# A change to a kernel

A Trainium2 kernel in raw Bass. Each change is traced through the code before it is run; then its result is given, and at the end why.

## The inputs

From the reference program:

~~~python
D_MODEL = 1024
BATCH = 1
SEQ = 512
DEPTH = 2
GRID_W = 64
CHUNK = 128
Q_BLOCK = 128
D_A = D_MODEL // 2
H_A = 8
HD_A = D_A // H_A
D_B = D_MODEL // 2
HEAD_DIM = 64
H_B = D_B // HEAD_DIM
KV_HEADS = 2
Q_PER_KV = H_B // KV_HEADS
D_KV = KV_HEADS * HEAD_DIM
ROPE_AXIS_DIM = HEAD_DIM // 2
ROPE_THETA = 10000.0
EPS = 1e-6
SPLITS = (D_A, D_A, D_A, D_B, D_KV, D_KV, D_B)
D_IN = sum(SPLITS)
D_MIX = D_A + D_B
DEPTH_2 = 1
N_META = 16
BLOCK = 128
PAD = BLOCK - N_META
SB_HEADS = 8
SB_WIDTH = SB_HEADS * HEAD_DIM
SWA_Q_HEADS = 16
SWA_KV_HEADS = 2
SWA_GROUP = SWA_Q_HEADS // SWA_KV_HEADS
SWA_WIDTH = SWA_Q_HEADS * HEAD_DIM
SWA_KV_WIDTH = SWA_KV_HEADS * HEAD_DIM
WINDOW = 128
RMS_EPS = 1e-6
SPLITS_2 = (SB_WIDTH, SB_WIDTH, SB_WIDTH, SWA_WIDTH, SWA_KV_WIDTH, SWA_KV_WIDTH, SB_WIDTH, SWA_WIDTH, D_MODEL, D_MODEL)
IN_COLS = sum(SPLITS_2)
_drawn_inputs = setup_inputs
def setup_inputs(seed=0):
    out = dict(first_inputs(seed))
    for name, value in second_inputs(seed + 1).items():
        if name != "x":
            out[name + "_2"] = value
    return out
def setup_inputs(seed=0):
    import zlib
    import numpy as np
    out = dict(_drawn_inputs(seed))
    spreads = {}
    factors = {'ln_a_b': 3.499,
     'q_norm_g': 8.0,
     'k_norm_g': 8.0,
     'meta_tokens_2': 4.277,
     'norm_gain_2': 8.0,
     'attn_sinks_2': 8.0,
     'final_norm_gain_2': 2.711}
    for name, (base, spread) in spreads.items():
        noise = np.random.default_rng([zlib.crc32(name.encode()), seed]).standard_normal(out[name].shape)
        drawn = base * np.exp(spread * noise) if base else spread * noise
        out[name] = __import__('jax').numpy.asarray(drawn.astype(out[name].dtype))
    for name, factor in factors.items():
        out[name] = (out[name] * factor).astype(out[name].dtype)
    return out
~~~

## The kernel

This version passes the check below. Parts that the changes do not touch are left out, as marked.

~~~python
import numpy as np
import concourse.bass as bass
from concourse import mybir
from contextlib import ExitStack
F32 = mybir.dt.float32
F32R = mybir.dt.float32r
ALU = mybir.AluOpType
ACT = mybir.ActivationFunctionType
AX = mybir.AxisListType
I32 = mybir.dt.int32
P = 128
SEQ, D = 512, 1024
NT, KT = SEQ // P, D // P
# ... lines 14 to 17 left out
DEPTH = 2
# ... lines 19 to 25 left out
SLABS = len(IN_SLABS) + OUT_SLABS
UNITS_BY_SLAB = [6, 8, 12, 16, 20, 22, 24, 26, 28, 30, 31, 32, 36, 40, 47, 48]
UNITS = 48
CREDIT = 5
FIRST_UNITS = [(0, 0), (0, 1), (1, 0), (1, 1), (0, 2), (0, 3), (1, 2), (1, 3)]
TILE_UNITS = [3, 4, 7, 8]
# ... lines 32 to 37 stand in the diff
META = 16
SB_Q, SB_K, SB_V, SW_Q, SW_K, SB_Z, SW_Z, G_SB, G_SW = 0, 512, 1024, 1536, 2560, 2816, 3328, 4352, 5376
HALF_K2 = (0, 1, 9, 10, 11, 12, 33, 34, 35, 36)
SLABS2 = [("w_in_2", SB_V, 8), ("w_in_2", SB_V + 256, 8)]
SLABS2 += [("w_in_2", SB_K, 8), ("w_in_2", SB_Q, 8), ("w_in_2", SB_Z, 8)]
SLABS2 += [("w_in_2", SB_K + 256, 8), ("w_in_2", SB_Q + 256, 8), ("w_in_2", SB_Z + 256, 8)]
SLABS2 += [("w_in_2", SW_K, 8)]
SLABS2 += [("w_in_2", SW_Q + 256 * i, 8) for i in range(4)] + [("w_in_2", SW_Z + 256 * i, 8) for i in range(4)]
SLABS2 += [("w_in_2", G_SB, 8), ("w_in_2", G_SW, 8), ("w_in_2", G_SB + 256, 8)]
SLABS2 += [("w_branch_sb_2", 0, 4), ("w_branch_swa_2", 0, 8)]
for i in range(1, 4):
    SLABS2 += [("w_in_2", G_SB + 256 * i, 8)] * (i > 1)
    SLABS2 += [("w_in_2", G_SW + 256 * i, 8), ("w_branch_sb_2", 256 * i, 4), ("w_branch_swa_2", 256 * i, 8)]
SLABS2 += [("w_out_2", 256 * i, 8) for i in range(4)]
# ... lines 52 to 55 left out
QK_SLAB = [3, 2, 3, 2, 6, 5, 6, 5]
QK_BANK = [4, 5, 6, 7, 5, 1, 5, 1]
GATE_UNIT = [16, 17, 23, 24]
# ... lines 59 to 65 stand in the diff
GATE_ENDS = [2, 5, 8, 11, 14]
GATE_SLAB_HI, GATE_SLAB_LOW = [3, 4, 6, 7], [4, 5, 7, 8]
BRANCH_HI, BRANCH_LOW = [9, 10], [12, 13]
Z_AT = [0, 512, 1024, 896]
# ... lines 70 to 77 left out
def build(nc, a, out):
    with ExitStack() as ctx:
        names = {}
        def sem(name):
            names[name] = ctx.enter_context(nc.semaphore(name))
            return names[name]
        at = [(nc.sbuf_base + 63) // 64 * 64]
        def sb(name, shape, dt=F32, offset=None):
            size = 4 * int(np.prod(shape[1:]))
            size = (size + 31) // 32 * 32
            if offset is None:
                offset = at[0]
                at[0] += size
                assert at[0] <= nc.sbuf_usable_end, (name, at[0], nc.sbuf_usable_end)
            t = nc.alloc_sbuf_tensor_at(name, shape, dt, offset=offset)
            return t
        def pad():
            at[0] += (origin - at[0]) % 512
        def region(size):
            at[0] += size
            assert at[0] <= nc.sbuf_usable_end, (at[0], nc.sbuf_usable_end)
            return at[0] - size
        KB = 1024
        ident = sb("ident", [P, P])
        origin = at[0]
# ... lines 103 to 111 stand in the diff
        fold = sb("fold", [P, 64])
        pad()
        row_gain = sb("row_gain", [P, D])
        r_gain = at[0]
        qk_gain = sb("qk_gain", [P, 2, HD])
        at[0] = r_gain + 2048
        r_sbias = at[0]
        sbias = sb("sbias", [P, 4, P])
        r_rope = at[0]
        rope = sb("rope", [P, 2, NT, HD])
        small = sb("small", [P, 256])
        base2 = at[0]
        r_y = region(16 * KB)
# ... lines 125 to 144 left out
        t1 = sb("t1", [P, SEQ], F32, r_z)
        t2 = sb("t2", [P, SEQ], F32, r_z + 2 * KB)
# ... lines 147 to 156 left out
        at[0] = base2
        r_ysb = at[0]
        ysb = sb("ysb", [P, 2, 4, SEQ], F32R)
        consts_r = sb("consts_r", [P, CONSTS - 8], F32R)
        small2 = sb("small2", [P, 256], F32, r_gain)
        rope_m = sb("rope_m", [META, 2, HD], F32, r_gain + KB)
        sink = sb("sink", [P, 16], F32, r_gain + 3 * KB // 2)
        sb_start = at[0]
# ... lines 165 to 177 left out
        sp_ = sb("sp", [P, 2, Z_ALL])
# ... lines 179 to 182 left out
        at[0] = sb_start
# ... lines 184 to 195 left out
        tok_start = at[0]
        tokw = sb("tokw", [P, NT, 1280])
        at[0] = tok_start
        pw = sb("pw", [P, 4, 2, 256])
        pwt = sb("pwt", [P, 2, 2, SEQ], F32R)
        assert at[0] <= tok_start + 20 * KB
        tz = sb("tz", [P, 2, SEQ], F32, tok_start + 20 * KB)
        tg = sb("tg", [P, 4, SEQ])
# ... lines 204 to 214 stand in the diff
            return tz[:, c % 2, :]
        def stick_bank(h, b):
            return 4 * (h % 2) + b
# ... lines 218 to 246 left out
        def wide(ap):
            return ap.rearrange("p (k a) n -> p k (a n)", a=2)
# ... lines 249 to 265 left out
        ps = ctx.enter_context(nc.psum_tensor("ps", [P, 8, SEQ], F32))
        O_BANK, T_BANK, F_BANK = 3, 4, 6
        x_loaded = [sem(f"x_loaded{t}") for t in range(NT)]
# ... lines 269 to 273 left out
        w_loaded = [sem(f"w_loaded{i}") for i in range(RING)]
# ... lines 275 to 277 left out
        whi_done = sem("whi_done")
        slab_split = sem("slab_split")
        unit_done = sem("unit_done")
# ... lines 281 to 306 left out
        ga_tanh = sem("ga_tanh")
        gb_tanh = sem("gb_tanh")
        gate_ready = sem("gate_ready")
# ... lines 310 to 323 stand in the diff
        hm_ready = sem("hm_ready")
        sv_hi, sv_lo = sem("sv_hi"), sem("sv_lo")
        z_tanh, gate_done = sem("z_tanh"), sem("gate_done")
# ... lines 327 to 333 left out
        w_lo = sem("w_lo")
        sbo_done, sbo_copied, sbo_read = sem("sbo_done"), sem("sbo_copied"), sem("sbo_read")
        ysb_ready = sem("ysb_ready")
        meta_sq, meta_step, meta_root = sem("meta_sq"), sem("meta_step"), sem("meta_root")
        km_masked, kt_done, km_hi, km_lo = sem("km_masked"), sem("kt_done"), sem("km_hi"), sem("km_lo")
# ... lines 339 to 346 stand in the diff
        tokm_copied = sem("tokm_copied")
        gate_slab_hi, branch_hi = sem("gate_slab_hi"), sem("branch_hi")
        rope2_done = sem("rope2_done")
# ... lines 350 to 358 left out
        g_tanh = sem("g_tanh")
        merged = sem("merged")
        sum_ready = sem("sum_ready")
        fin_sq, last_sum, last_ready = sem("fin_sq"), sem("last_sum"), sem("last_ready")
        last_gained = sem("last_gained")
        fin_ready = sem("fin_ready")
        block = ctx.enter_context(nc.Block())
        @block.sync
        def _(sp):
            sp.dma_start(x[:, 0, 0:512], a["x"][0, 0:P, 0:512]).then_inc(x_loaded[0], 16)
            sp.dma_start(ident[:], a["ident"]).then_inc(const_loaded, 16)
            with sp.Fori(0, DEPTH) as l:
# ... lines 371 to 375 left out
                def w_in_slab(i):
                    col, w = IN_SLABS[i]
                    if i in HALF_K:
                        at_ = (col // 512 * 512 + (col // 256 % 2) * (4 * P * DIN1)) - D * DIN1
                        return bass.AP(a["w_in"].tensor, next_w_in + at_, [[DIN1, P], [P * DIN1, 4], [1, 512]])
                    return bass.AP(a["w_in"].tensor, next_w_in + (col - D * DIN1), [[DIN1, P], [P * DIN1, KT], [1, w]])
                def w_out_slab(i):
                    at_ = 512 * (i // 2) + (i % 2) * (4 * P * D) - D * D
                    return bass.AP(a["w_out"].tensor, next_w_out + at_, [[D, P], [P * D, 4], [1, 512]])
                def slab(i):
                    n = i - len(IN_SLABS)
                    w = 256 if n >= 0 else IN_SLABS[i][1]
                    src = w_out_slab(n) if n >= 0 else w_in_slab(i)
                    sp.wait_ge(slab_split, l * SLABS + i + 1)
                    sp.sem_inc(slab_asked, 1)
                    whole = n >= 0 or i in HALF_K
                    if i == 0:
                        for piece, loaded in enumerate((first_loaded, w_loaded[0])):
                            at_ = bass.AP(src.tensor, src.offset + 2 * piece * P * DIN1,
# ... lines 395 to 403 left out
                sp.wait_ge(tlo_done, l * 39)
# ... lines 405 to 407 left out
                sp.wait_ge(x_back, l * 4 + 4)
                sp.wait_ge(whi_done, l * SLABS + 2)
                g = lambda dst, src, **kw: sp.dma_start(dst, src, **kw).then_inc(gain_loaded, 16)
# ... lines 411 to 419 left out
                sp.wait_ge(vn_ready, l * 4 + 4)
                sp.dma_start(row_gain[:], rows_to_all(a["post_g"], row_at, D)).then_inc(post_loaded, 16)
                sp.wait_ge(xs_ready, l * 4 + 4)
                sp.dma_start(norm_gain[:], rows_to_all(a["norm_gains"], next_row_at, D)).then_inc(norm_loaded, 16)
                for i in range(9, SLABS):
                    slab(i)
            def slab2(j):
                name, col, n = SLABS2[j]
                src = a[name][0].rearrange("(k p) n -> p k n", p=P)
                dst = raw[j % RING][:, 0:n, :]
                if j in HALF_K2:
                    at_, k0 = col // 512 * 512, 4 * (col // 256 % 2)
                    src, dst = src[:, k0:k0 + 4, at_:at_ + 512], wide(raw[j % RING])
                else:
                    src = src[:, :, col:col + 256]
                sp.wait_ge(slab_split, DEPTH * SLABS + j + 1)
                if j == 0:
                    sp.dma_start(dst[:, 0:2, :], src[:, 0:2, :]).then_inc(first_loaded, 16)
                    sp.dma_start(dst[:, 2:4, :], src[:, 2:4, :]).then_inc(w_loaded[0], 16)
                else:
                    sp.dma_start(dst, src).then_inc(w_loaded[j % RING], 16)
            slab2(0)
            slab2(1)
            late = lambda dst, src, **kw: sp.dma_start(dst, src, **kw).then_inc(late_loaded, 16)
            sp.wait_ge(pv_done, 8 * DEPTH)
            late(pre_gain[:], bass.AP(a["norm_gains"].tensor, DEPTH * D, [[1, P], [P, KT]]),
                 allow_slow_non_contiguous=True)
            late(consts_f[:], a["consts"])
            sp.dma_start(meta_row[:], a["meta_tokens_2"]).then_inc(meta_loaded, 16)
            for c in range(2):
                late(rope[:, c, :, :], a["rope2"][c, META:, :].rearrange("(t p) d -> p t d", p=P))
            late(rope_m[:], a["rope2"][:, 0:META, :].rearrange("c p d -> p c d"))
# ... lines 452 to 464 stand in the diff
            pool.sem_inc(slab_split, RING)
            pool.memset(eps_tile, EPS).then_inc(pool_const, 1)
# ... lines 467 to 482 left out
            with pool.Fori(0, DEPTH) as l:
# ... lines 484 to 494 left out
                for t in range(NT):
                    v = vn_buffer(t)
                    pool.wait_ge(vn_scaled, l * 4 + t + 1)
                    pool.tensor_tensor(v, v, row_gain[:, 0:512], ALU.mult).then_inc(pch, 1)
# ... lines 499 to 542 left out
            pool.wait_ge(slab_split, DEPTH * SLABS + RING + 9)
# ... lines 544 to 546 left out
            for j in range(10, 18):
                if j in (13, 14):
                    continue
                if j == 15:
                    pool.wait_ge(slab_split, DEPTH * SLABS + RING + j)
# ... lines 552 to 557 left out
            def window_out_lo(w):
# ... lines 559 to 561 left out
                pool.tensor_tensor(qw[:, 4 * u + 1:4 * u + 4:2, q], yw[:, w % 2], qw[:, 4 * u:4 * u + 4:2, q].bitcast(F32),
                                   ALU.subtract).then_inc(ysw_ready, 1)
            def part_low(j, n, parts, hi_part):
                s, k = j % RING, slice(2 * n, 2 * n + 2)
                pool.wait_ge(hi_part, n + 1)
                ins = pool.tensor_tensor(wlo[s][:, k, :], raw[s][:, k, :], whi[s][:, k, :].bitcast(F32), ALU.subtract)
                if n == parts - 1:
                    ins.then_inc(slab_split, 1)
            pool.wait_ge(slab_split, DEPTH * SLABS + RING + 19)
            for w in range(16):
                nk = P + (META if w < 4 else P)
                pool.wait_ge(inv_ready, w + 1)
                for i in (2 * w, 2 * w + 1):
                    at_ = 128 + 4 * (i % 4)
                    pool.tensor_tensor(pw[:, i % 4, :, 0:nk], pw[:, i % 4, :, 0:nk],
                                       insert_dim(small2[:, at_:at_ + 2], 2, nk), ALU.mult).then_inc(pw_ready, 1)
# ... lines 578 to 581 left out
                if w in GATE_SLAB_LOW:
                    part_low(19, GATE_SLAB_LOW.index(w), 4, gate_slab_hi)
                if w in BRANCH_LOW:
                    part_low(20, BRANCH_LOW.index(w), 2, branch_hi)
            for w in (14, 15):
# ... lines 587 to 594 stand in the diff
                split2_lo(j)
            for t in range(NT):
                if t == 3:
                    pool.wait_ge(fin_sq, 4)
                    first = small2[:, 16:17]
                    pool.tensor_tensor(first, first, eps_tile[:, 0:1], ALU.add).then_inc(last_sum, 1)
                    pool.wait_ge(last_sum, 1)
                pool.wait_ge(fin_sq, t + 1 + t // 3)
                m = small2[:, 8 + t:9 + t]
                pool.tensor_tensor(m, m, small2[:, 16:17] if t == 3 else eps_tile[:, 0:1], ALU.add)\
                    .then_inc(pool_step, 1)
                pool.wait_ge(pool_step, 4 + 15 * DEPTH + t + 1)
                pool.tensor_tensor(small2[:, 12 + t:13 + t], m, minus_half[:, 0:1], ALU.pow).then_inc(fin_root, 1)
        N_DCH = a["N_DCH"]
        @block.scalar
        def _(act):
            act.dma_start(x[:, 0, 512:], a["x"][0, 0:P, 512:]).then_inc(x_loaded[0], 16)
            act.dma_start(norm_gain[:], rows_to_all(a["norm_gains"], 0, D)).then_inc(norm_loaded, 16)
            def split_hi(l, i):
# ... lines 614 to 616 left out
                act.wait_ge(w_loaded[s], l * (8 * SLABS) + 16 * (i // RING) + 16)
                before = UNITS_BY_SLAB[n - RING] + UNITS * (i // SLABS - (n < RING))
                act.wait_ge(unit_done, l * UNITS + before + CREDIT)
                if n == len(IN_SLABS):
                    act.activation(whi[s][:, 0:4, :], raw[s][:, 0:4, :], ACT.Copy).then_inc(mix_slab_hi, 1)
                    act.activation(whi[s][:, 4:8, :], raw[s][:, 4:8, :], ACT.Copy).then_inc(whi_done, 1)
                    return
                act.activation(whi[s][:, :, 0:w], raw[s][:, :, 0:w], ACT.Copy).then_inc(whi_done, 1)
            def first_slab_hi(l, i, piece):
                if piece == 0:
                    act.wait_ge(first_loaded, l * 16 + 16 * (i // SLABS) + 16)
                    act.wait_ge(unit_done, l * UNITS + UNITS_BY_SLAB[SLABS - RING] + UNITS * (i // SLABS - 1) + CREDIT)
                else:
                    act.wait_ge(w_loaded[0], l * (8 * SLABS) + 16 * (i // RING) + 16)
                k = slice(4 * piece, 4 * piece + 4)
                act.activation(whi[0][:, k, :], raw[0][:, k, :], ACT.Copy).then_inc(whi_done if piece else first_hi, 1)
# ... lines 633 to 817 left out
            base = DEPTH * UNITS + CREDIT
            def link(ins, n=1):
                sent[0] += n
                ins.then_inc(ach, 1)
                act.wait_ge(ach, sent[0])
            def split2(j):
                s, n = j % RING, SLABS2[j][2]
                act.wait_ge(w_loaded[s], 16 * (DEPTH * SLABS // RING + j // RING + 1))
                act.wait_ge(unit_done, base + (UNITS_BY_SLAB2[j - 2] if j >= 2 else (UNITS_BY_SLAB[14] - UNITS, 0)[j]))
                act.activation(whi[s][:, 0:n, :], raw[s][:, 0:n, :], ACT.Copy).then_inc(whi_done, 1)
            def unit(n):
                act.wait_ge(unit_done, base + n)
# ... lines 830 to 999 left out
            def part_hi(j, n, parts, hi_part):
                s, k = j % RING, slice(2 * n, 2 * n + 2)
                if n == 0:
                    act.wait_ge(w_loaded[s], 16 * (DEPTH * SLABS // RING + j // RING + 1))
                    act.wait_ge(unit_done, base + UNITS_BY_SLAB2[j - 2])
                ins = act.activation(whi[s][:, k, :], raw[s][:, k, :], ACT.Copy)
                ins.then_inc(hi_part, 1)
                if n == parts - 1:
                    act.wait_ge(hi_part, parts)
                    act.sem_inc(whi_done, 1)
# ... lines 1010 to 1021 left out
            for w in range(17):
# ... lines 1023 to 1036 left out
                if w in GATE_ENDS:
                    merge_tanh(1 + GATE_ENDS.index(w))
# ... lines 1039 to 1042 left out
            split2(22)
            split2(23)
            for g in range(1, 4):
                j = 17 + 4 * g
                for k in range(2) if g > 1 else (1,):
                    for c in (2 * g, 2 * g + 1):
                        unit(53 + 8 * g + 2 * k + c % 2 + 1)
                        act.wait_ge(merged, c - 1)
                        act.activation(gate_tile(c, k), ps[:, 4 + 2 * k + c % 2, :], ACT.Tanh, scale=0.5)\
# ... lines 1052 to 1075 stand in the diff
                link(dve.tensor_copy(hi, src))
                return dve.tensor_tensor(lo, src, hi.bitcast(F32), ALU.subtract)
            def normalise(l, ahead, t):
                dve.wait_ge(norm_loaded, l * 16 + ahead * 16 + 16)
                dve.wait_ge(norm_root, l * 4 + ahead * 4 + t + 1)
                dve.scalar_tensor_tensor(xs[:, t, :], x[:, t, :], norm_rs[:, t:t + 1], norm_gain[:], ALU.mult,
                                         ALU.mult).then_inc(xs_ready, 1)
            def first_slab_low(l, i, piece):
                if piece == 0:
                    dve.wait_ge(first_hi, l + i // SLABS + 1)
                else:
                    dve.wait_ge(whi_done, l * SLABS + i + 1)
                    dve.wait_ge(slab_split, l * SLABS + RING + i)
                k = slice(4 * piece, 4 * piece + 4)
                dve.tensor_tensor(wlo[0][:, k, :], raw[0][:, k, :], whi[0][:, k, :].bitcast(F32),
                                  ALU.subtract).then_inc(slab_split if piece else first_low, 1)
            def transposed_x(l, ahead, t, halves=(0, 1)):
                for half in halves:
                    dve.wait_ge(h_hi, l * 8 + ahead * 8 + 2 * t + half + 1)
                    k, n = slice(4 * half, 4 * half + 4), slice(t * P, t * P + P)
                    dve.tensor_tensor(hlo[:, k, n], ps[:, 2 * t + half, :].rearrange("p (k n) -> p k n", k=4),
                                      hhi[:, k, n].bitcast(F32), ALU.subtract).then_inc(h_ready, 1)
            def slab_low(l, i):
                s = i % RING
                w = IN_SLABS[i % SLABS][1] if i % SLABS < len(IN_SLABS) else 256
                dve.wait_ge(whi_done, l * SLABS + i + 1)
                dve.wait_ge(slab_split, l * SLABS + RING + i)
                dve.tensor_tensor(wlo[s][:, :, 0:w], raw[s][:, :, 0:w], whi[s][:, :, 0:w].bitcast(F32),
                                  ALU.subtract).then_inc(slab_split, 1)
            FIRST = 0
            dve.sem_inc(x_back, 4)
# ... lines 1107 to 1117 left out
            for l in range(DEPTH):
                transposed_x(l, 0, 3)
                count = [FIRST]
                def link(ins):
                    count[0] += 1
                    ins.then_inc(dch, 1)
                    dve.wait_ge(dch, l * N_DCH + count[0])
# ... lines 1125 to 1376 left out
            base = DEPTH * UNITS + CREDIT
            count = [FIRST]
            def link(ins):
                count[0] += 1
                ins.then_inc(dch, 1)
                dve.wait_ge(dch, l * N_DCH + count[0])
            def split(hi, lo, src):
                return parts(link, hi, lo, src)
            def low(lo, src, hi, scale=None):
                if scale is None:
                    return dve.tensor_tensor(lo, src, hi.bitcast(F32), ALU.subtract)
                return dve.scalar_tensor_tensor(lo, src, scale, hi.bitcast(F32), ALU.mult, ALU.subtract)
# ... lines 1389 to 1446 left out
            def slab2_low(j):
                dve.wait_ge(whi_done, DEPTH * SLABS + j + 1)
                dve.wait_ge(slab_split, DEPTH * SLABS + RING + j)
                low(wlo[j % RING][:], raw[j % RING][:], whi[j % RING][:]).then_inc(slab_split, 1)
# ... lines 1451 to 1591 left out
            def transposed_lo(w):
                for kb in range(2):
                    dve.wait_ge(tw_hi, 10 + 2 * w + kb + 1)
                    low(pwt[:, 1, kb, :], ps[:, 4 + kb, :], pwt[:, 0, kb, :]).then_inc(tw_lo, 1)
# ... lines 1596 to 1629 left out
            for w in range(18):
                if w < 16:
                    window_norm(w)
                if w == 0:
                    slab2_low(18)
# ... lines 1635 to 1637 left out
                    transposed_lo(w - 1)
                if w == 15:
                    slab2_low(21)
# ... lines 1641 to 1682 stand in the diff
                for k in range(n):
                    pe.matmul(out_ap, lhsT=lhi(k), rhs=rhi(k), start=first and k == 0, stop=False, skip_group_check=True)
                    pe.matmul(out_ap, lhsT=lhi(k), rhs=rlo(k), start=False, stop=False, skip_group_check=True)
                    m = pe.matmul(out_ap, lhsT=llo(k), rhs=rhi(k), start=False, stop=last and k == n - 1,
                                  skip_group_check=True)
                return m
# ... lines 1689 to 1696 left out
            pe.sem_inc(unit_done, CREDIT)
# ... lines 1698 to 1706 left out
            with pe.Fori(0, DEPTH) as l:
                def slab_here(i):
                    pe.wait_ge(slab_split, l * SLABS + RING + i + 1)
                def by_token(i, t, out_ap):
                    s, w = i % RING, IN_SLABS[i][1]
                    product(out_ap, lambda k: hhi[:, k, t * P:t * P + P], lambda k: hlo[:, k, t * P:t * P + P],
                            lambda k: whi[s][:, k, 0:w], lambda k: wlo[s][:, k, 0:w], KT).then_inc(unit_done, 1)
                def by_token_half(i, half, t, turned_between=None):
                    s = i % RING
                    hi, lo = wide(whi[s]), wide(wlo[s])
                    m = None
                    for at_ in (0, 2):
                        if at_ and turned_between is not None:
                            x_transposed(l, 0, turned_between)
                        if (i, t) == (0, 0):
                            pe.wait_ge(*((slab_split, l * SLABS + RING + 1) if at_ else (first_low, l + 1)))
# ... lines 1723 to 1726 left out
                    m.then_inc(unit_done, 1)
# ... lines 1728 to 1856 left out
                for i, t, piece in halves_of_two + [(i, t, None) for i, t in whole]:
# ... lines 1858 to 1872 left out
                    tt = slice(t * P, t * P + P)
                    o = ps[:, 2 * t + i // 2, :]
                    hi, lo = wide(whi[i % RING]), wide(wlo[i % RING])
# ... lines 1876 to 1883 left out
            def slab2_here(j):
                pe.wait_ge(slab_split, DEPTH * SLABS + RING + j + 1)
            def tokens(j, t, out_ap):
                s, tt = j % RING, slice(t * P, t * P + P)
                product(out_ap, lambda k: hhi[:, k, tt], lambda k: hlo[:, k, tt],
                        lambda k: whi[s][:, k, :], lambda k: wlo[s][:, k, :], KT).then_inc(unit_done, 1)
            def tokens_half(j, half, t, turned_between=None):
                s, tt = j % RING, slice(t * P, t * P + P)
                hi, lo = wide(whi[s]), wide(wlo[s])
# ... lines 1893 to 1969 left out
            def z_cols(h, j, frm):
                at_ = Z_AT[j] % SEQ
# ... lines 1972 to 2185 left out
            for w in range(17):
# ... lines 2187 to 2191 left out
                elif w >= 15:
# ... lines 2193 to 2195 left out
                    stick_branch(20, w - 15).then_inc(unit_done, 1)
# ... lines 2197 to 2205 left out
            for part in range(2):
                for e in range(2):
# ... lines 2208 to 2214 left out
                    if part:
                        m.then_inc(unit_done, 1)
            for g in range(1, 4):
                for k in range(1 if g == 1 else 0, 4):
                    j = 17 + 4 * g + k
                    slab2_here(j)
                    for e in range(2):
                        c = 2 * g + e
                        if k >= 2:
                            pe.wait_ge(merged, c - 1)
                        elif g == 1:
                            pe.wait_ge(*((g_tanh, 6) if e else (swo_read, 16)))
                        elif (g, k) == (2, 0):
                            pe.wait_ge(tw_lo, 42)
                        else:
                            pe.wait_ge(g_tanh, 4 * (g - 1) + 2 * k + e + 1)
                        if k < 2:
                            m = columns(j, e, ps[:, 4 + 2 * k + e, :])
                        elif k == 2:
                            m = stick_branch(j, e)
# ... lines 2235 to 2255 stand in the diff
    row = np.repeat(np.arange(rows, dtype=np.float32), 64)
    col = np.tile(np.arange(64, dtype=np.float32), rows)
    tab = np.zeros((2, SEQ, HD), np.float32)
    for ax, pos in enumerate((row, col)):
# ... lines 2260 to 2305 left out
~~~

## The check

Each version is built for the chip and then run in the instruction-level simulator with its race detector on. The run must end, and the outputs must be finite and agree with the reference within bounds. A version can fail by a data race, a semaphore race, a deadlock, NaN or inf, wrong values, a read of memory that it has not written, or a refusal by the build. The simulator fills memory that was never written with NaN and refuses most reads of bytes that still belong to an earlier tile.

## Change 1, to the kernel above

~~~diff
--- before.py
+++ after.py
@@ -32,6 +32,11 @@
 TILE_AT = {3: 2}
 LAST_TILE_AT = 4
 LAST_UNITS = [(2, 0), (2, 1), (3, 0), (3, 1), (2, 2), (3, 2), (2, 3), (3, 3)]
+OUT_PRODUCTS = ["p1", "p2", "p5", "p6", "p7", "p3", "p4"]
+OUT_MADE = {"s01": 1, "t1": 2, "t3": 3, "s23": 4, "t2": 5, "t4": 6}
+OUT_HI = {"t1": 1, "s1": 2, "t3": 3, "s2": 4, "t2": 5, "s3": 6, "s4": 7, "b22": 8, "t4": 9}
+OUT_LO = {"t1": 1, "s1": 2, "t2": 3, "s2": 4, "s3": 5, "t3": 6, "s4": 7, "b22": 8, "t4": 9}
+OUT_READ = {"p1": 2, "p6": 4, "p5": 6, "p7": 8}
 OUT_UNITS = [3, 4, 6, 8]
 RING = 2
 DIN2 = 6400
@@ -59,7 +64,7 @@
 GATE_BANK = [4, 5, 1, 5]
 SUM_BANK, META_BANK = 3, 7
 UNITS_BY_SLAB2 = [7, 10, 13, 15, 17, 21, 22, 24, 29, 33, 37, 41, 45] + [47 + 2 * i for i in range(20)] + \
-                 [89, 93, 100, 101]
+                 [87, 89]
 DVE_SLABS = [21, 24, 28, 32]
 TURNS_AT = [(), (0,), (1, 2), (3, 4), (5, 6), (7, 8), (9,), ()]
 GATE_STEPS = [2, 5, 8, 10, 13, 16, 18, 21, 24, 26, 29, 32, 34, 36, 40]
@@ -103,9 +108,17 @@
         x = sb("x", [P, NT, D])
         raw = [sb(f"raw{i}", [P, KT, 256]) for i in range(RING)]
         whi = [sb(f"whi{i}", [P, KT, 256], F32R) for i in range(RING)]
+        r_w0 = at[0] - 8 * KB * RING
         wlo = [sb(f"wlo{i}", [P, KT, 256], F32R) for i in range(RING)]
+        r_h = at[0]
         hhi = sb("hhi", [P, KT, SEQ], F32R)
         hlo = sb("hlo", [P, KT, SEQ], F32R)
+        b12 = sb("b12", [P, 4, SEQ], F32, r_h)
+        b22 = sb("b22", [P, 4, SEQ], F32, r_h + 8 * KB)
+        b21_parts = sb("b21_parts", [P, 2, 4, SEQ], F32R, r_h + 16 * KB)
+        b22_parts = sb("b22_parts", [P, 2, 4, SEQ], F32R, r_h + 16 * KB)
+        s1_parts = sb("s1_parts", [P, 2, 4, 256], F32R, r_w0)
+        s2_parts = sb("s2_parts", [P, 2, 4, 256], F32R, r_w0 + 8 * KB * RING)
         pre_gain = sb("pre_gain", [P, KT])
         rows_of = sb("rows_of", [P, 8])
         rows_of_four = sb("rows_of_four", [P, 4])
@@ -204,11 +217,20 @@
         tg_next = sb("tg_next", [P, 2, SEQ])
         at[0] = sb_start + 32 * KB
         mg = sb("mg", [P, 2, KT, SEQ], F32R)
-        mgf = sb("mgf", [P, SEQ])
+        mgf = sb("mgf", [P, SEQ], F32, at[0])
+        mgf8 = sb("mgf8", [P, KT, SEQ])
+        t1_parts = sb("t1_parts", [P, 2, 4, SEQ], F32R, r_ysb)
+        t4_parts = sb("t4_parts", [P, 2, 4, SEQ], F32R, r_ysb)
+        t3_parts = sb("t3_parts", [P, 2, 4, SEQ], F32R, sb_start)
+        s4_parts = sb("s4_parts", [P, 2, 4, 256], F32R, sb_start + 16 * KB)
+        t2f = sb("t2f", [P, 4, SEQ], F32, sb_start + 24 * KB)
         at[0] = sb_start + 32 * KB
         consts_f = sb("consts_f", [P, CONSTS])
         meta_row = sb("meta_row", [META, D])
         junk2 = tg[:].rearrange("p a n -> p (a n)")[:, 0:D]
+        ROWS = (slice(0, 256), slice(256, 512))
+        def out_unit(product, m=1):
+            return 85 + 2 * OUT_PRODUCTS.index(product) + m + 1
         def gate_tile(c, k):
             return tg_next[:, c % 2, :] if (c // 2, k) == (1, 0) else tg[:, 2 * (c % 2) + k, :]
         def tgz(c):
@@ -310,14 +332,12 @@
         ug_done = sem("ug_done")
         ya_ready = sem("ya_ready")
         yb_ready = sem("yb_ready")
-        sqp_done = sem("sqp_done")
         o_scaled = sem("o_scaled")
         dch = sem("dch")
         ach = sem("ach")
         pch = sem("pch")
         out_done = sem("out_done")
         late_loaded = sem("late_loaded")
-        final_loaded = sem("final_loaded")
         meta_loaded = sem("meta_loaded")
         start_done, consts_ready = sem("start_done"), sem("consts_ready")
         mt_done = sem("mt_done")
@@ -339,8 +359,10 @@
         ln_meta, sp_meta, sprm_hi, sprm_lo = sem("ln_meta"), sem("sp_meta"), sem("sprm_hi"), sem("sprm_lo")
         z_first, terms_read = sem("z_first"), sem("terms_read")
         meta_summed, meta_z, meta_exp = sem("meta_summed"), sem("meta_z"), sem("meta_exp")
+        b12_loaded, b22_loaded = x_loaded[2:4]
+        out_made, out_hi = sem("out_made"), sem("out_hi")
+        out_lo, out_read = sem("out_lo"), sem("out_read")
         wrm_hi, wrm_lo, metao_done = sem("wrm_hi"), sem("wrm_lo"), sem("metao_done")
-        ymain_done = sem("ymain_done")
         tokw_copied = sem("tokw_copied")
         vw_hi, vw_lo, vw_clear = sem("vw_hi"), sem("vw_lo"), sem("vw_clear")
         km_clear, fold_ready = sem("km_clear"), sem("fold_ready")
@@ -452,13 +474,18 @@
             late(sink[:], rows_to_all(a["attn_sinks_2"], 0, 16))
             sp.wait_ge(x_back, 4 * DEPTH + 4)
             late(row_gain[:], rows_to_all(a["final_norm_gain_2"], 0, D))
-            for j in range(2, len(SLABS2)):
+            for j in range(2, 34):
                 slab2(j)
+            second = a["w_out_2"][0].rearrange("(k p) n -> p k n", p=P)[:, :, 512:1024]
+            sp.wait_ge(unit_done, DEPTH * UNITS + CREDIT + 81)
+            sp.dma_start(b12[:], second[:, 0:4, :]).then_inc(b12_loaded, 16)
+            slab2(34)
+            sp.dma_start(b22[:], second[:, 4:8, :]).then_inc(b22_loaded, 16)
             for t in range(3):
                 sp.wait_ge(fin_ready, t + 1)
                 sp.dma_start(out[0, t * P:t * P + P, :], x[:, t, :]).then_inc(out_done, 16)
             sp.wait_ge(fin_ready, 4)
-            sp.dma_start(out[0, 3 * P:, 0:512], x[:, 3, 0:512]).then_inc(out_done, 16)
+            sp.dma_start(out[0, 3 * P:, 512:], x[:, 3, 512:]).then_inc(out_done, 16)
             sp.wait_ge(out_done, 16 * 5)
         @block.gpsimd
         def _(pool):
@@ -587,8 +614,8 @@
                 window_gated(w)
                 window_out_lo(w - 1)
             window_out_lo(15)
-            for j in range(22, len(SLABS2)):
-                if j in DVE_SLABS or j == 36:
+            for j in range(22, 33):
+                if j in DVE_SLABS:
                     continue
                 if j - 1 in DVE_SLABS:
                     pool.wait_ge(slab_split, DEPTH * SLABS + RING + j)
@@ -1052,24 +1079,46 @@
                             .then_inc(g_tanh, 1)
                     split2(j + 2 + k)
                 split2(j + 4)
-                split2(j + 5)
-            split2(35)
-            split2(36)
+                if g < 3:
+                    split2(j + 5)
+            def b_hi(dst, src, made, free):
+                act.wait_ge(out_made, made)
+                unit(free)
+                act.activation(dst, src, ACT.Copy).then_inc(out_hi, 1)
+            def s_hi(dst, c, rows, free):
+                act.wait_ge(out_made, OUT_MADE["s23"])
+                if free:
+                    unit(free)
+                act.activation(dst, mgf8[:, c:c + 4, ROWS[rows]], ACT.Copy, scale=0.5).then_inc(out_hi, 1)
+            act.wait_ge(w_loaded[0], 16 * (DEPTH * SLABS // RING + 34 // RING + 1))
+            unit(81)
+            act.activation(b21_parts[:, 0], wide(raw[0]), ACT.Copy).then_inc(whi_done, 1)
+            b_hi(t1_parts[:, 0], wide(raw[1]), OUT_MADE["t1"], 83)
+            s_hi(s1_parts[:, 0], 4, 1, 85)
+            b_hi(t3_parts[:, 0], b12[:], OUT_MADE["t3"], 85)
+            s_hi(s2_parts[:, 0], 0, 0, 85)
+            b_hi(wide(whi[1]), t2f[:], OUT_MADE["t2"], out_unit("p1"))
+            s_hi(mg[:, 0, 0:4, ROWS[1]], 0, 1, 0)
+            s_hi(s4_parts[:, 0], 4, 0, 85)
+            act.wait_ge(b22_loaded, 32)
+            b_hi(b22_parts[:, 0], b22[:], OUT_MADE["t2"], out_unit("p2"))
+            b_hi(t4_parts[:, 0], wide(raw[0]), OUT_MADE["t4"], out_unit("p5"))
             for t in range(3):
                 act.wait_ge(sum_ready, t + 1)
                 act.activation(junk2, x[:, t, :], ACT.Square, scale=ROOT, accum_out=small2[:, 8 + t:9 + t])\
                     .then_inc(fin_sq, 1)
                 act.wait_ge(fin_sq, t + 1)
-            for half, at_ in ((0, 16), (1, 11)):
-                act.wait_ge(sum_ready, 4 + half)
+            for n, at_ in enumerate((16, 11)):
+                half = 1 - n
+                act.wait_ge(sum_ready, 4 + n)
                 act.activation(junk2[:, 0:512], x[:, 3, 512 * half:512 * half + 512], ACT.Square, scale=ROOT,
                                accum_out=small2[:, at_:at_ + 1]).then_inc(fin_sq, 1)
-                act.wait_ge(fin_sq, 4 + half)
+                act.wait_ge(fin_sq, 4 + n)
             act.wait_ge(last_gained, 2)
             act.wait_ge(fin_root, 4)
-            act.activation(x[:, 3, 512:], tg[:, 2, :], ACT.Copy, scale=small2[:, 15:16]).then_inc(last_ready, 1)
+            act.activation(x[:, 3, 0:512], tg[:, 2, :], ACT.Copy, scale=small2[:, 15:16]).then_inc(last_ready, 1)
             act.wait_ge(last_ready, 1)
-            act.dma_start(out[0, 3 * P:, 512:], x[:, 3, 512:]).then_inc(out_done, 16)
+            act.dma_start(out[0, 3 * P:, 0:512], x[:, 3, 0:512]).then_inc(out_done, 16)
         @block.vector
         def _(dve):
             def parts(link, hi, lo, src):
@@ -1641,42 +1690,113 @@
                 if w < 14:
                     window_max(w + 2)
                     window_bias(w + 2)
+            def merge_product(g, c, k):
+                dve.wait_ge(unit_done, base + 53 + 8 * g + (4 if g else 6) + 2 * k + c % 2 + 1)
+                t = gate_tile(c, k)
+                link(dve.scalar_tensor_tensor(t, t, 1.0, ps[:, 2 * k + c % 2, :], ALU.add, ALU.mult))
+            def merge_sum(c):
+                rows = slice(0, SEQ) if c >= 4 else ROWS[0]
+                link(dve.tensor_tensor(mgf8[:, c, :], gate_tile(c, 0), gate_tile(c, 1), ALU.add))
+                link(dve.tensor_scalar(mg[:, 0, c, rows], mgf8[:, c, rows], 0.5, None, ALU.mult))
+                low(mg[:, 1, c, rows], mgf8[:, c, rows], mg[:, 0, c, rows], 0.5).then_inc(merged, 1)
+                dve.wait_ge(merged, c + 1)
+            def token_sums(c):
+                a11, a21 = (mgf8[:, c:c + 2, rows] for rows in ROWS)
+                a12, a22 = (mgf8[:, c + 4:c + 6, rows] for rows in ROWS)
+                link(dve.tensor_tensor(a22, a21, a22, ALU.add))
+                link(dve.tensor_tensor(a21, a11, a21, ALU.subtract))
+                link(dve.tensor_tensor(a11, a22, a11, ALU.subtract))
+                dve.tensor_tensor(a12, a12, a11, ALU.subtract).then_inc(out_made, 1)
+            def out_slab_low(j, lo, hi):
+                dve.wait_ge(whi_done, DEPTH * SLABS + j + 1)
+                dve.wait_ge(slab_split, DEPTH * SLABS + RING + j)
+                low(lo, wide(raw[j % RING]), hi).then_inc(slab_split, 1)
             for g in range(4):
                 if g:
                     slab2_low(DVE_SLABS[g])
                 for c in (2 * g, 2 * g + 1):
                     dve.wait_ge(g_tanh, 4 * g + 2 + c % 2 + 1)
-                    for k in range(2):
-                        dve.wait_ge(unit_done, base + 53 + 8 * g + (4 if g else 6) + 2 * k + c % 2 + 1)
-                        t = gate_tile(c, k)
-                        link(dve.scalar_tensor_tensor(t, t, 1.0, ps[:, 2 * k + c % 2, :], ALU.add, ALU.mult))
-                    link(dve.tensor_tensor(mgf[:, :], gate_tile(c, 0), gate_tile(c, 1), ALU.add))
-                    link(dve.tensor_scalar(mg[:, 0, c, :], mgf[:, :], 0.5, None, ALU.mult))
-                    low(mg[:, 1, c, :], mgf[:, :], mg[:, 0, c, :], 0.5).then_inc(merged, 1)
-                    dve.wait_ge(merged, c + 1)
-            slab2_low(36)
+                    merge_product(g, c, 0)
+                    if c == 6:
+                        out_slab_low(33, wide(wlo[1]), wide(whi[1]))
+                        dve.wait_ge(b12_loaded, 32)
+                        dve.wait_ge(slab_split, DEPTH * SLABS + RING + 34)
+                        dve.tensor_tensor(wide(raw[1]), b12[:], wide(raw[1]), ALU.subtract).then_inc(out_made, 1)
+                        out_slab_low(34, b21_parts[:, 1], b21_parts[:, 0])
+                        dve.wait_ge(out_hi, OUT_HI["t1"])
+                        dve.wait_ge(out_made, OUT_MADE["t1"])
+                        low(t1_parts[:, 1], wide(raw[1]), t1_parts[:, 0]).then_inc(out_lo, 1)
+                    merge_product(g, c, 1)
+                    merge_sum(c)
+                    if c == 5:
+                        token_sums(0)
+                    if c == 6:
+                        dve.wait_ge(b22_loaded, 32)
+                        dve.tensor_tensor(b12[:], b22[:], b12[:], ALU.subtract).then_inc(out_made, 1)
+            token_sums(2)
+            dve.wait_ge(out_made, OUT_MADE["s23"])
+            def s_low(dst, c, rows, hi, name):
+                dve.wait_ge(out_hi, OUT_HI[name])
+                low(dst, mgf8[:, c:c + 4, ROWS[rows]], hi, 0.5).then_inc(out_lo, 1)
+            def add_out(t, half, bank, product, m):
+                dve.wait_ge(unit_done, base + out_unit(product, m))
+                v = x[:, t, 512 * half:512 * half + 512]
+                return dve.tensor_tensor(v, v, ps[:, bank, :], ALU.add)
             def final_norm(t):
                 dve.wait_ge(fin_root, t + 1)
                 dve.scalar_tensor_tensor(x[:, t, :], x[:, t, :], small2[:, 12 + t:13 + t], row_gain[:], ALU.mult,
                                          ALU.mult).then_inc(fin_ready, 1)
             def last_half(half):
-                v, o = x[:, 3, 512 * half:512 * half + 512], (mgf[:, :], tg[:, 2, :])[half]
-                dve.tensor_tensor(v, v, ps[:, 6 + half, :], ALU.add).then_inc(sum_ready, 1)
-                dve.wait_ge(sum_ready, 4 + half)
+                n = 1 - half
+                v, o = x[:, 3, 512 * half:512 * half + 512], (mgf[:, :], tg[:, 2, :])[n]
+                dve.wait_ge(sum_ready, 4 + n)
                 dve.tensor_tensor(o, v, row_gain[:, 512 * half:512 * half + 512], ALU.mult).then_inc(last_gained, 1)
-            for t in range(3):
-                dve.wait_ge(unit_done, base + 93 + OUT_UNITS[t])
-                v = x[:, t, :].rearrange("p (b n) -> p b n", b=2)
-                dve.tensor_tensor(v, v, ps[:, 2 * t:2 * t + 2, :], ALU.add).then_inc(sum_ready, 1)
-                if t in (1, 2):
-                    final_norm(t - 1)
+            s_low(s1_parts[:, 1], 4, 1, s1_parts[:, 0], "s1")
+            for m in range(2):
+                add_out(m, 0, 4 + m, "p1", m).then_inc(out_read, 1)
+            dve.wait_ge(out_made, OUT_MADE["t1"])
+            dve.wait_ge(unit_done, base + 85)
+            dve.tensor_tensor(t2f[:], b22[:], wide(raw[1]), ALU.subtract).then_inc(out_made, 1)
+            dve.wait_ge(out_made, OUT_MADE["t2"])
+            dve.wait_ge(out_hi, OUT_HI["t2"])
+            low(wide(wlo[1]), t2f[:], wide(whi[1])).then_inc(out_lo, 1)
+            s_low(s2_parts[:, 1], 0, 0, s2_parts[:, 0], "s2")
+            s_low(mg[:, 1, 0:4, ROWS[1]], 0, 1, mg[:, 0, 0:4, ROWS[1]], "s3")
+            dve.wait_ge(out_made, OUT_MADE["t3"])
+            dve.wait_ge(out_hi, OUT_HI["t3"])
+            low(t3_parts[:, 1], b12[:], t3_parts[:, 0]).then_inc(out_lo, 1)
+            dve.wait_ge(slab_split, DEPTH * SLABS + RING + 35)
+            dve.tensor_tensor(wide(raw[0]), wide(raw[0]), t2f[:], ALU.subtract).then_inc(out_made, 1)
+            add_out(0, 1, 4, "p6", 0).then_inc(out_read, 1)
+            s_low(s4_parts[:, 1], 4, 0, s4_parts[:, 0], "s4")
+            add_out(1, 1, 5, "p6", 1).then_inc(out_read, 1)
+            dve.wait_ge(out_hi, OUT_HI["b22"])
+            low(b22_parts[:, 1], b22[:], b22_parts[:, 0]).then_inc(out_lo, 1)
+            for m in range(2):
+                add_out(2 + m, 1, 2 + m, "p5", m).then_inc(out_read, 1)
+            add_out(2, 1, 4, "p7", 0).then_inc(out_read, 1)
+            dve.wait_ge(out_made, OUT_MADE["t4"])
+            dve.wait_ge(out_hi, OUT_HI["t4"])
+            low(t4_parts[:, 1], wide(raw[0]), t4_parts[:, 0]).then_inc(out_lo, 1)
+            dve.wait_ge(out_read, OUT_READ["p5"])
+            add_out(3, 1, 5, "p7", 1).then_inc(out_read, 1)
+            dve.wait_ge(out_read, OUT_READ["p1"])
+            for m in range(2):
+                link(add_out(m, 0, 6 + m, "p2", m))
+            dve.wait_ge(out_read, OUT_READ["p6"])
+            for m in range(2):
+                add_out(m, 1, 2 + m, "p3", m).then_inc(sum_ready, 1)
+            final_norm(0)
+            add_out(2, 0, 4, "p4", 0).then_inc(sum_ready, 1)
+            final_norm(1)
+            dve.sem_inc(sum_ready, 1)
+            last_half(1)
+            final_norm(2)
+            add_out(3, 0, 5, "p4", 1).then_inc(sum_ready, 1)
             last_half(0)
-            final_norm(2)
-            dve.wait_ge(unit_done, base + 93 + OUT_UNITS[3])
-            last_half(1)
             dve.wait_ge(last_gained, 2)
             dve.wait_ge(fin_root, 4)
-            dve.tensor_scalar(x[:, 3, 0:512], mgf[:, :], small2[:, 15:16], None, ALU.mult).then_inc(fin_ready, 1)
+            dve.tensor_scalar(x[:, 3, 512:], mgf[:, :], small2[:, 15:16], None, ALU.mult).then_inc(fin_ready, 1)
         @block.tensor
         def _(pe):
             def product(out_ap, lhi, llo, rhi, rlo, n, first=True, last=True):
@@ -2235,21 +2355,47 @@
                         else:
                             m = columns(j, e, ps[:, 2 + e, :], lambda k: qw[:, 2 * k, :], lambda k: qw[:, 2 * k + 1, :])
                         m.then_inc(unit_done, 1)
-            for i, t in [(i, t) for i in range(2) for t in range(NT)] + LAST_UNITS:
-                if t == 0:
-                    slab2_here(33 + i)
-                tt = slice(t * P, t * P + P)
-                o = ps[:, 2 * t + i // 2, :]
-                hi, lo = wide(whi[(33 + i) % RING]), wide(wlo[(33 + i) % RING])
-                if (i, t) == (0, 0):
-                    pe.wait_ge(merged, 7)
-                for n in range(4):
-                    c = 4 * (i % 2) + n
-                    if t == 0 and i == 1 and n == 3:
-                        pe.wait_ge(merged, 8)
-                    m = product(o, lambda _: mg[:, 0, c, tt], lambda _: mg[:, 1, c, tt], lambda _: hi[:, n, :],
-                                lambda _: lo[:, n, :], 1, first=c == 0, last=c == KT - 1)
-                m.then_inc(unit_done, 1)
+            def out_product(bank, m, tokens_of, w_hi, w_lo, first):
+                at_ = slice(P * m, P * m + P)
+                hi, lo = tokens_of
+                return product(ps[:, bank + m, :], lambda k: hi[:, k, at_], lambda k: lo[:, k, at_],
+                               lambda k: w_hi[:, k, :], lambda k: w_lo[:, k, :], 4, first=first)
+            def merged_part(c, rows):
+                return mg[:, 0, c:c + 4, ROWS[rows]], mg[:, 1, c:c + 4, ROWS[rows]]
+            def parts_of(ap):
+                return ap[:, 0], ap[:, 1]
+            slab2_here(33)
+            pe.wait_ge(g_tanh, 16)
+            pe.wait_ge(merged, 4)
+            for m in range(2):
+                out_product(4, m, merged_part(0, 0), wide(whi[1]), wide(wlo[1]), True).then_inc(unit_done, 1)
+            slab2_here(34)
+            pe.wait_ge(merged, 8)
+            for m in range(2):
+                out_product(6, m, merged_part(4, 0), *parts_of(b21_parts), True).then_inc(unit_done, 1)
+            pe.wait_ge(out_lo, OUT_LO["t1"])
+            pe.wait_ge(out_lo, OUT_LO["s1"])
+            for m in range(2):
+                out_product(2, m, parts_of(s1_parts), *parts_of(t1_parts), True).then_inc(unit_done, 1)
+            pe.wait_ge(out_lo, OUT_LO["t2"])
+            pe.wait_ge(out_lo, OUT_LO["s2"])
+            for m in range(2):
+                pe.wait_ge(out_read, OUT_READ["p1"] - 1 + m)
+                out_product(4, m, parts_of(s2_parts), wide(whi[1]), wide(wlo[1]), False).then_inc(unit_done, 1)
+            pe.wait_ge(out_lo, OUT_LO["s3"])
+            pe.wait_ge(out_lo, OUT_LO["t3"])
+            for m in range(2):
+                pe.wait_ge(out_read, OUT_READ["p6"] - 1 + m)
+                out_product(4, m, merged_part(0, 1), *parts_of(t3_parts), False).then_inc(unit_done, 1)
+            pe.wait_ge(out_lo, OUT_LO["s4"])
+            pe.wait_ge(out_lo, OUT_LO["b22"])
+            for m in range(2):
+                pe.wait_ge(out_read, OUT_READ["p5"] - 1 + m)
+                out_product(2, m, parts_of(s4_parts), *parts_of(b22_parts), False).then_inc(unit_done, 1)
+            pe.wait_ge(out_lo, OUT_LO["t4"])
+            for m in range(2):
+                pe.wait_ge(out_read, OUT_READ["p7"] - 1 + m)
+                out_product(4, m, merged_part(4, 1), *parts_of(t4_parts), False).then_inc(unit_done, 1)
 def axial_tables():
     rows, f = SEQ // 64, 16
     inv = (np.float32(10000.0) ** (-np.arange(0, 32, 2, dtype=np.float32) / np.float32(32))).astype(np.float32)
~~~

### Trace

1. Hunks in order.
- Constants: new OUT_PRODUCTS, OUT_MADE, OUT_HI, OUT_LO, OUT_READ; the UNITS_BY_SLAB2 tail becomes [87, 89].
- Allocation: b12, b22 and b21_parts/b22_parts lie over hhi/hlo; s1_parts and s2_parts over whi[0] and wlo[0].
- Allocation: mgf8 (16 KiB) after mg, with mgf over its first 2 KiB; t1/t4_parts over ysb; t3_parts, s4_parts and t2f in the 32 KiB from sb_start.
- Semaphores: sqp_done, final_loaded and ymain_done go; b12_loaded, b22_loaded = x_loaded[2:4]; out_made, out_hi, out_lo and out_read are new.
- SP: slabs 2..33, b12, slab 34, b22; the last store takes the upper half of tile 3.
- Pool: stops at slab 32. ACT: new hi parts; tile 3's halves swap. DVE: token sums, T matrices, low parts, adds, a bare `dve.sem_inc(sum_ready, 1)`. PE: seven products on banks 2..7.

2. The algebra. token_sums leaves S1 = A21+A22 in a22, S3 = A11-A21 in a21, S2 = S1-A11 in a11, S4 = A12-S2 in a12. T1 = b12-raw[1] = B12-B11, T3 = b22-b12, T2 = b22-T1, and raw[0]-t2f = B21-T2, which is -T4, so P4 may be added. Tiles 0,1 take P1+P2 on the left and P1+P6, then P5+P3, on the right. Tiles 2,3 take P1+P6+P7+P4 on the left and P1+P6+P7, then P5, on the right. A22 for P4 is in mg because merge_sum writes all rows for c >= 4. The values agree.

3. Unit counts. Index 32 of UNITS_BY_SLAB2 is 47+38 = 85. p1 gives 86,87; p2 88,89; p5 90,91; p6 92,93; p7 94,95; p3 96,97; p4 98,99. The PE's order matches OUT_PRODUCTS.

4. Semaphore tables. DVE makes s01 (c=5), t1, t3 (c=6), s23, t2, t4: values 1..6. ACT's order t1,s1,t3,s2,t2,s3,s4,b22,t4 is OUT_HI's. DVE's low order t1,s1,t2,s2,s3,t3,s4,b22,t4 is OUT_LO's. out_read: p1 gives 1,2; p6 3,4; p5 5,6; p7 7,8. All agree.

5. Is there a cycle at c == 6? DVE has unit 82 and needs whi_done for slab 33. ACT's split2(33) needs unit 83, whose PE product waits on merged 6, already set after c=5. b12 needs unit 81. Slab 34's load needs slab 32's low, done at the start of g=3. ACT then splits slab 34, takes out_made 2 and writes t1 hi after unit 83. DVE goes on. No cycle.

6. PSUM reuse. p1 writes banks 4,5 after `pe.wait_ge(g_tanh, 16)`; p2 follows on 6,7. Banks 2,3 held the merge products, closed by `pe.wait_ge(merged, 8)`. p6 waits on out_read 1,2, p7 on 3,4, p3 on 5,6, p4 on 7,8: each is the read of the same bank. Accumulation with start=False is sound: the Trainium skill's PSUM page says an add happens where an earlier matmul left the bit set, and stop changes nothing. The earlier start=True covered the whole bank.

7. Overlays on weights and activations. hhi/hlo are last read at unit 81, the gate columns of slab 30; SP and ACT wait for 81. whi[0]/wlo[0] are last read at 85, and s1/s2 wait for 85. ysb ends at unit 83. whi[1] takes T2 after out_unit("p1") = 87. t2f and t3 wait for 85. b22_parts hi waits for p2's 89, t4 for p5's 91. raw[1], overwritten by T1, was read by ACT (whi_done) and DVE (slab_split wait of RING+34). These close.

8. Does `b12_loaded` at 32 mean one earlier 16? The loads of x tiles 2 and 3 are in left-out lines, so this cannot be settled here.

9. Space: mgf8 ends at sb_start + 80 KiB. The printed allocations put sb_start at about 108 + 16 KiB plus consts_r, from the base. tg lies at tok_start + 16 KiB, and tok_start follows left-out lines. An overlap of mgf8 with tg, or too little space, is possible; the total cannot be formed.

10. The end of DVE. sum_ready is raised by the p3 adds (1, 2), by `add_out(2, 0, 4, "p4", 0).then_inc(sum_ready, 1)` (meant as 3), then by `dve.sem_inc(sum_ready, 1)` (meant as 4), then by the last add (5). ACT waits `sum_ready, t + 1`: 3 for tile 2, then 4 and 5 for tile 3's halves.

11. Is the bare increment ordered behind the add of tile 2? Between them stands only `final_norm(1)`, which waits on fin_root 2. Pool makes that from fin_sq 2, which ACT makes from sum_ready 2. Neither depends on the p4 add. The Trainium skill's PSUM page says a sequencer-only instruction waits for earlier instructions to be dispatched, not completed, so its increment can come first. The printed code knows this elsewhere: in part_hi `act.wait_ge(hi_part, parts)` stands before `act.sem_inc(whi_done, 1)`.

12. Consequence. sum_ready can go 2 → 3 by the bare increment while the tile 2 add is still in flight. ACT's wait for 3 then passes and squares x[:, 2, :] while DVE writes its left half. The wait for 3 can be met by two different increments with no order between them. The wait for 4 needs both, so tile 3 is not hit by this.

13. Is x[:, 3, 512:] complete at sum_ready 4? Its last add is p7 m=1, raised on out_read 8. DVE later waits on dch in `link(add_out(m, 0, 6 + m, "p2", m))`, behind that add on a strict FIFO queue, so it is done. The same kind of wait is missing for the p4 add of tile 2.

14. Other tail checks. mgf over mgf8[:, 0] is written only after DVE has waited for out_hi 9, past every ACT read. out_done gets five increments of 16: three tiles, SP's upper half, ACT's lower half. fin_ready 4 is raised by the upper half's scaling. ACT's tg[:, 2] use is closed by last_gained 2.

15. Weighing. The products, tables and banks hold together. The fault that the printed lines show on every build is the unordered `dve.sem_inc(sum_ready, 1)` behind the p4 add, met by ACT's wait for 3; the data race on x[:, 2, :] follows from it. The space question of step 9 and the x_loaded count of step 8 stay open and rank lower. A semaphore race is the forecast.

Verdict before the run: it fails with a semaphore race (chance of passing: 24 in 100).

### Result

The version failed with a data race.

~~~text
RaceCondition: Single-core race (core 0)
READ(x_50) without proper synchronization with prior op WRITE(x_50) which is DVE instruction #966, but this READ is only synchronized with DVE instructions through #962.
Prior Instruction I-4539 : DVE TensorTensor wait:S[unit_done]>=191 out=[dt.float32@x_50_set+2560:[[4096, 128], [1, 512]]] in=[dt.float32@x_50_set+2560:[[4096, 128], [1, 512]], dt.float32@ps_set+1024:[[4096, 128], [1, 512]]] op=AluOpType.add  update:S[out_read]++1
Current Instruction I-4543 : DVE TensorTensor wait:S[unit_done]>=195 out=[dt.float32@x_50_set+2560:[[4096, 128], [1, 512]]] in=[dt.float32@x_50_set+2560:[[4096, 128], [1, 512]], dt.float32@ps_set+2048:[[4096, 128], [1, 512]]] op=AluOpType.add  update:S[out_read]++1
~~~

## Trying a fix

Both instructions are DVE adds on x at element 2560, which is x[:, 2, 512:]. The prior one waits for unit 191 = 101+90: the p5 add with m=0, which raises out_read to 5. The current one waits for 195 = 101+94: the p7 add. It reads what the p5 add (#966) writes, but DVE is synchronized only through #962. The new line for p7, m=0 stands before `dve.wait_ge(out_read, OUT_READ["p5"])`, which protects m=1 only. A repair needs that wait before the first p7 add as well; out_read 6 covers both p5 adds. The same slip, an earlier add's completion taken for granted, stands at `dve.sem_inc(sum_ready, 1)`: it can overtake the tile 2 p4 add, as step 11 says, so DVE first needs sum_ready 3.

~~~diff
--- before.py
+++ after.py
@@ -1775,4 +1775,5 @@
             for m in range(2):
                 add_out(2 + m, 1, 2 + m, "p5", m).then_inc(out_read, 1)
+            dve.wait_ge(out_read, OUT_READ["p5"])
             add_out(2, 1, 4, "p7", 0).then_inc(out_read, 1)
             dve.wait_ge(out_made, OUT_MADE["t4"])
@@ -1790,4 +1791,5 @@
             add_out(2, 0, 4, "p4", 0).then_inc(sum_ready, 1)
             final_norm(1)
+            dve.wait_ge(sum_ready, 3)
             dve.sem_inc(sum_ready, 1)
             last_half(1)
~~~

Both p5 adds have completed when the first p7 add starts, and the bare increment follows the tile 2 add, so ACT's wait for 3 counts a finished tile. Each new wait counts increments of adds already issued on DVE, whose PE products do not depend on anything later, so no cycle arises and no count changes. The left-out allocations could still hide an overlap of mgf8 with tg, visible only as wrong values. That risk is smaller than the chance of a pass. Chance of passing: 85 in 100.

The patched version passed the check.

The pass confirms that ordering the p5 adds before the first p7 add removes the reported race; it was not run on a chip. This cures the fault and undoes nothing of the change. For p7 with m = 0, `out_read` 5 would do, so waiting for 6 also orders the second p5 add. The `sum_ready` wait was not tested alone. The overlap feared in the forecast need not be "visible only as wrong values": the check also refuses reads of an earlier tile's bytes.

## Why change 1 failed

The rule, supplied by the message, is that queue order on DVE does not count: a read of a sum needs an observed completion of the add that wrote it. The p7 add's own wait was on the PE, whose product had waited for the first p6 add. Counting back over b22 low, the second p6 add and s4 low gives that add as the printed bound. Before the change each element of `x` took one add from PSUM in this last stage, so no running sum was left open there.

The second rule is for `dve.sem_inc(sum_ready, 1)`: where every increment is of 1, as here, one that a wait does not count must be ordered after that wait or after the increments that it counts. ACT's wait for 3 counts the tile 2 add, and the bare increment is ordered after neither, because the sequencer can run it while the add is in flight, as the Trainium skill's PSUM page explains. The run stopped before it.

On a chip, the Trainium skill's VectorE page says a same-engine read after write is unsafe without a semaphore, yet reports that one intervening DVE op removed the stale read in its cases. The second p5 add intervenes here, so harm is unclear (not run).

The trace in hindsight. No step paired the p5 and p7 adds on tile 2. Step 2 listed "P1+P6+P7, then P5" as algebra, with the order reversed: the printed code adds p5 first. Step 6 followed `out_read` only for PSUM banks and did not follow the running sums in `x`. Writing the adds in printed order would have shown the wait below the first p7 add.

Step 13 leaned on the FIFO queue to call an earlier add done; it argued from a later completion, so the message does not refute it, but the queue alone would not have sufficed.

The fault of steps 10 to 12 was well reasoned but comes later in program order; the first run stopped before settling it. The patched version puts a wait for 3 before the bare increment, and its pass does not show what the line would have done alone. Step 15 was wrong to rank it as the fault to expect and to forecast a semaphore race: the run reported a data race that no step had found.

To carry over. When partial sums are added in place over several DVE instructions, list each address's writer and next reader, and find a wait, direct or through another engine, or an explicit drain, by which the reader has observed the writer's completion. A wait on the other operand's producer, where that is on another engine, covers the sum only if that producer was itself ordered after the add that wrote it.
